# A change to a kernel

A Trainium2 kernel in Tile. Each change is traced through the code before it is run; then its result is given, and at the end why.

## The inputs

From the reference program:

~~~python
D_MODEL = 2048
BATCH = 1
SEQ = 512
DEPTH = 2
GRID_W = 64
CTX_LEN = 256
EPS = 1e-6
ROPE_BASE = 10000.0
CHUNK = 64
Q_BLOCK = 128
RET_HEADS = 4
RET_HD = 128
D_RET = RET_HEADS * RET_HD
GDN_HEADS = 4
GDN_HD = 128
D_GDN = GDN_HEADS * GDN_HD
GDN_CONV = 5
MLA_HEADS = 8
MLA_NOPE = 128
MLA_ROPE = 64
MLA_VD = 128
MLA_Q_RANK = 768
MLA_KV_RANK = 512
D_MLA = MLA_HEADS * MLA_VD
MLA_SCALE = (MLA_NOPE + MLA_ROPE) ** -0.5
D_MIX = D_RET + D_GDN + D_MLA
IN_SPLITS = (D_RET, D_RET, D_RET, D_RET,
             D_GDN, D_GDN, D_GDN, D_GDN, 2 * GDN_HEADS, 2 * GDN_HEADS,
             MLA_Q_RANK, MLA_KV_RANK, MLA_ROPE, D_MLA)
D_IN = sum(IN_SPLITS)
kernel_name = 'hybrid_ret_gdn_mla_prefix_dit'
_drawn_inputs = setup_inputs
def setup_inputs(seed: int = 0) -> dict:
    key = jax.random.key(seed)
    ks = jax.random.split(key, 20)
    f32 = jnp.float32
    def normal(k, shape, scale):
        return jax.random.normal(k, shape, f32) * scale
    def gain(k, shape):
        return 1.0 + 0.02 * jax.random.normal(k, shape, f32)
    base_decay = jnp.log(1.0 - 2.0 ** (-5.0 - jnp.arange(RET_HEADS, dtype=f32)))
    ret_log_decay = base_decay * jnp.exp(0.1 * jax.random.normal(ks[8], (DEPTH, 2, RET_HEADS), f32))
    dt = jnp.exp(jax.random.uniform(ks[10], (DEPTH, 2, GDN_HEADS), f32, math.log(1e-3), math.log(1e-1)))
    gdn_dt_bias = dt + jnp.log(-jnp.expm1(-dt))
    gdn_a_log = jnp.log(jax.random.uniform(ks[11], (DEPTH, 2, GDN_HEADS), f32, 1.0, 16.0))
    return {
        'x': normal(ks[0], (BATCH, SEQ, D_MODEL), 1.0),
        'c': normal(ks[1], (BATCH, D_MODEL), 1.0),
        'ctx': normal(ks[2], (BATCH, CTX_LEN, D_MODEL), 1.0),
        'c_ctx': normal(ks[3], (D_MODEL,), 1.0),
        'ada_w': normal(ks[4], (DEPTH, D_MODEL, 3 * D_MODEL), 0.5 * D_MODEL ** -0.5),
        'ada_b': normal(ks[5], (DEPTH, 3 * D_MODEL), 0.02),
        'norm_w': gain(ks[6], (DEPTH, D_MODEL)),
        'w_in': normal(ks[7], (DEPTH, D_MODEL, D_IN), D_MODEL ** -0.5),
        'ret_log_decay': ret_log_decay,
        'ret_norm_w': gain(ks[9], (DEPTH, RET_HD)),
        'gdn_conv_w': normal(ks[12], (DEPTH, GDN_CONV, 3 * D_GDN), GDN_CONV ** -0.5),
        'gdn_a_log': gdn_a_log,
        'gdn_dt_bias': gdn_dt_bias,
        'gdn_norm_w': gain(ks[13], (DEPTH, GDN_HD)),
        'mla_q_norm_w': gain(ks[14], (DEPTH, MLA_Q_RANK)),
        'mla_w_qb': normal(ks[15], (DEPTH, MLA_Q_RANK, MLA_HEADS * (MLA_NOPE + MLA_ROPE)), MLA_Q_RANK ** -0.5),
        'mla_kv_norm_w': gain(ks[16], (DEPTH, MLA_KV_RANK)),
        'mla_w_kvb': normal(ks[17], (DEPTH, MLA_KV_RANK, MLA_HEADS * (MLA_NOPE + MLA_VD)), MLA_KV_RANK ** -0.5),
        'w_out': normal(ks[18], (DEPTH, D_MIX, D_MODEL), D_MIX ** -0.5),
        'final_norm_w': gain(ks[19], (D_MODEL,)),
    }
def setup_inputs(seed=0):
    import zlib
    import numpy as np
    out = dict(_drawn_inputs(seed))
    spreads = {}
    factors = {'ada_b': 2.975,
     'norm_w': 8.0,
     'ret_norm_w': 8.0,
     'gdn_norm_w': 8.0,
     'mla_q_norm_w': 8.0,
     'mla_w_qb': 4.093,
     'mla_kv_norm_w': 8.0,
     'final_norm_w': 2.916}
    for name, (base, spread) in spreads.items():
        noise = np.random.default_rng([zlib.crc32(name.encode()), seed]).standard_normal(out[name].shape)
        drawn = base * np.exp(spread * noise) if base else spread * noise
        out[name] = __import__('jax').numpy.asarray(drawn.astype(out[name].dtype))
    for name, factor in factors.items():
        out[name] = (out[name] * factor).astype(out[name].dtype)
    return out
~~~

## The kernel

This version passes the check below. Parts that the changes do not touch are left out, as marked.

~~~python
import itertools
import math
from contextlib import ExitStack, contextmanager
import numpy as np
import concourse.bass as bass
import concourse.tile as tile
from concourse import mybir
from concourse._compat import with_exitstack
F32 = mybir.dt.float32
F32R = mybir.dt.float32r
F16 = mybir.dt.float16
AF = mybir.ActivationFunctionType
ALU = mybir.AluOpType
AX = mybir.AxisListType
PSUM = bass.MemoryType.PSUM
DRAM = bass.MemoryType.DRAM
P = 128
DM = 2048
NL = 512
NX = 256
NT = NL + NX
DEPTH = 2
KD = DM // P
EPS = 1e-6
GRID_W = 64
ROPE_BASE = 10000.0
HD = 128
C_RET = 0
C_GDN = 2048
C_AB = 4096
C_CQ = 4112
C_CKV = 4880
C_KR = 5392
C_MG = 5456
NCH = 6
NLEV = 7
PARTS = ((1, 1, 1), (2, 1))
RSCALE = 1024.0
def _rope_tables(dim):
    rows = NL // GRID_W
    row = np.repeat(np.arange(rows), GRID_W).astype(np.float32)
    col = np.tile(np.arange(GRID_W), rows).astype(np.float32)
    q = dim // 4
    inv = (np.float32(ROPE_BASE) ** (-np.arange(q, dtype=np.float32) / np.float32(q))).astype(np.float32)
    cos = np.zeros((dim, NL), np.float32)
    sin = np.zeros((dim, NL), np.float32)
    for half, pos in enumerate((row, col)):
        ang = inv[:, None] * pos[None, :]
        for part in range(2):
            o = half * 2 * q + part * q
            cos[o:o + q] = np.cos(ang)
            sin[o:o + q] = np.sin(ang) * (1.0 if part else -1.0)
    return cos, sin
def _consts():
    i = np.arange(P)
    r, c = i[:, None], i[None, :]
    big = np.float32(1e30)
    blocks = [np.eye(P)]
    cos_r, sin_r = _rope_tables(HD)
    cos_m, sin_m = _rope_tables(64)
    blocks.append((r <= c) * 1.0)
    blocks.append((r >= c) * 1.0)
    blocks.append(np.where(c >= r, 0.0, -big))
    blocks.append(np.where(c <= r, 0.0, -big))
    blocks.append(np.where(c < r, 0.0, big))
    blocks.append(np.where(c > r, 0.0, big))
    sel = np.zeros((P, 2))
    for g in range(4):
        for j in range(2):
            sel[32 * g + j, j] = 1.0
    blocks.append(sel)
    cst = np.concatenate(blocks, axis=1).astype(np.float32)
    lev = []
    for d in range(2):
        for n in range(NLEV):
            b = 1 << n
            same = (r // (2 * b)) == (c // (2 * b))
            hi_r, hi_c = (r % (2 * b)) >= b, (c % (2 * b)) >= b
            lev.append(same & (hi_c & ~hi_r if d == 0 else ~hi_c & hi_r))
    strip = lambda a: np.concatenate([a[32 * i:32 * i + 32, 32 * i:32 * i + 32] for i in range(4)], axis=0)
    lev = [lev[NLEV * d + n] for d in range(2) for n in (5, 6)] + [strip(lev[NLEV * d + n]) for n in range(5) for d in range(2)]
    lev = np.concatenate(lev + [r // 32 == c // 32, strip(np.eye(P))], axis=1).astype(np.float32)
    rope = np.concatenate([cos_r, sin_r], axis=1).astype(np.float32)
    ropem = np.concatenate([np.tile(cos_m, (2, 1)), np.tile(sin_m, (2, 1))], axis=1).astype(np.float32)
    delta = (np.arange(896)[None, :] - 384 - i[:, None]).astype(np.float32)
    return {"cst": cst, "lev": lev, "rope": rope, "ropem": ropem, "delta": delta}
@with_exitstack
def trunk(
    ctx: ExitStack,
    tc: tile.TileContext,
    x, c, ctxt, c_ctx, ada_w, ada_b, norm_w, w_in, ret_log_decay, ret_norm_w,
    gdn_conv_w, gdn_a_log, gdn_dt_bias, gdn_norm_w, mla_q_norm_w, mla_w_qb,
    mla_kv_norm_w, mla_w_kvb, w_out, final_norm_w,
    k_cst, k_lev, k_rope, k_ropem, k_delta,
    out,
):
    nc = tc.nc
    V, S, G, T = nc.vector, nc.scalar, nc.gpsimd, nc.tensor
    dma = nc.sync.dma_start
    const = ctx.enter_context(tc.tile_pool(name="const", bufs=1))
    lp = ctx.enter_context(tc.tile_pool(name="lp", bufs=32))
    wp = ctx.enter_context(tc.tile_pool(name="wp", bufs=2))
    wk = ctx.enter_context(tc.tile_pool(name="wk", bufs=1))
    ps = ctx.enter_context(tc.tile_pool(name="ps", bufs=1, space=PSUM))
    dr = ctx.enter_context(tc.tile_pool(name="dr", bufs=1, space=DRAM))
    def pz(name="z"):
        return ps.tile([P, 512], F32, name=name, tag="z", bufs=3)
    def pm(name="m"):
        return ps.tile([P, 1024], F32, name=name, tag="m", bufs=2)
    def pc(name="ch"):
        return ps.tile([P, 512], F32, name=name, tag="ch", bufs=1)
    def lslot(name, dt=F32R):
        return lp.tile([P, NT], dt, name=name, tag="L")
    BUFS = {"t": 4, "ev": 3, "p": 6, "d": 4, "xr": 1, "lacc": 1}
    def w_(tag, name, dt=F32, n=NT):
        return wk.tile([P, n], dt, name=name, tag=tag, bufs=BUFS[tag])
    mk = lambda name: w_("t", name)
    ev = lambda name: w_("ev", name)
    def abuf(name, n):
        return wk.tile([P, 1024], F32, name=name, tag="a", bufs=1)[:, :n]
    def hbuf(name, n, dt):
        t = wk.tile([P, 2048 // mybir.dt.size(dt)], dt, name=name, tag="h", bufs=5)
        return t[:, :n]
    XTAGS = ["ev"] * 3 + ["a", "xr", "lacc"] + ["d"] * 4 + ["p"] * 6
    def xtile(k):
        return abuf(f"xt{k}", NT) if XTAGS[k] == "a" else w_(XTAGS[k], f"xt{k}")
    S.preload_act_table_set("natural_log_exp_and_others")
    cst = const.tile([P, 7 * P + 2], F32, name="cst")
    dma(out=cst, in_=k_cst)
    blk = lambda j: cst[:, j * P:(j + 1) * P]
    ident = blk(0)
    gmask = (blk(1), blk(2))
    neg_t = (blk(3), blk(4))
    pos_s = (blk(5), blk(6))
    sel = cst[:, 7 * P:7 * P + 2]
    ones = const.tile([P, P], F32, name="ones")
    V.memset(ones, 1.0)
    one1 = const.tile([P, 1], F32, name="one1")
    V.memset(one1, 1.0)
    identk = const.tile([P, P], F32, name="identk")
    V.tensor_scalar(out=identk, in0=ident, scalar1=RSCALE, scalar2=None, op0=ALU.mult)
    ident16 = const.tile([P, P], F16, name="ident16")
    V.tensor_copy(ident16, ident)
    lev16 = const.tile([P, 992], F16, name="lev16")
    levf = lev16[:, :512].rearrange("p (d n c) -> p d n c", d=2, n=2)
    levc = lev16[:, 512:832].rearrange("p (n d c) -> p n d c", n=5, d=2)
    mask32 = lev16[:, 832:960].rearrange("p (a c) -> p a c", c=32)
    identc = lev16[:, 960:992]
    def bc_rows(name, src, n):
        t = const.tile([P, n], F32, name=name)
        G.dma_start(out=t, in_=src.partition_broadcast(P))
        return t
    ld_b = bc_rows("ld_b", ret_log_decay.rearrange("l d h -> (l d h)"), 16)
    al_b = bc_rows("al_b", gdn_a_log.rearrange("l d h -> (l d h)"), 16)
    dt_b = bc_rows("dt_b", gdn_dt_bias.rearrange("l d h -> (l d h)"), 16)
    ngx = const.tile([P, 16], F32, name="ngx")
    par = {}
    rows = lambda ap: ap.rearrange("(n p) -> n p", p=P)
    def col_params(parts, n, name):
        st = mk("pst")
        V.memset(st[:, :P], 0.0)
        o = 0
        for ap in parts:
            r = ap.shape[0] // P
            dma(out=st[o:o + r, :P], in_=rows(ap))
            o += r
        p_ = pz("pst_ps")
        T.transpose(p_[:, :P], st[:, :P], ident)
        d = const.tile([P, n], F32, name=name)
        V.tensor_copy(d, p_[:, :n])
        return d
    def load_params(l):
        par[l, 0] = col_params([ada_b[l], norm_w[l], final_norm_w], 80, f"par{l}0")
        par[l, 1] = col_params([gdn_conv_w[l].rearrange("j c -> (j c)"), mla_q_norm_w[l], mla_kv_norm_w[l],
                                ret_norm_w[l], gdn_norm_w[l]], 72, f"par{l}1")
    @contextmanager
    def prio(v):
        keep, tc.cur_priority = tc.cur_priority, v
        yield
        tc.cur_priority = keep
    def split(hi, lo, src):
        S.copy(hi, src)
        V.tensor_tensor(out=lo, in0=src, in1=hi.bitcast(F32), op=ALU.subtract)
    def load_w(segs, k0, n, m):
        with tc.high_priority():
            return load_w_(segs, k0, n, m)
    def load_w_(segs, k0, n, m):
        out_ = []
        for q0 in range(k0, k0 + n, 4):
            q = min(4, k0 + n - q0)
            raw = wp.tile([P, 4, P], F32, name="raw", tag="raw", bufs=3)
            for ap, c0, ncol in segs:
                dma(out=raw[:, :q, c0:c0 + ncol],
                    in_=ap[q0 * P:(q0 + q) * P].rearrange("(k p) c -> p k c", p=P))
            wh = wp.tile([P, 4, P], F32R, name="wh", tag="wh", bufs=3)
            wl = wp.tile([P, 4, P], F32R, name="wl", tag="wl", bufs=3)
            split(wh[:, :q, :m], wl[:, :q, :m], raw[:, :q, :m])
            out_ += [(wh[:, j, :m], wl[:, j, :m]) for j in range(q)]
        return out_
    def pmm(ws, xs, k0, nk, m, zl, zc, zc_open=True):
        ins = None
        for j, (wh, wl) in enumerate(ws):
            k = k0 + j
            xh, xl = xs[k]
            for w, xx, first, last in ((wh, xh, True, False), (wh, xl, False, False), (wl, xh, False, True)):
                st, sp = first and k == 0, last and k == nk - 1
                T.matmul(zl[:m], lhsT=w, rhs=xx[:, NX:], start=st, stop=sp)
                if zc is not None:
                    i = T.matmul(zc[:m, :NX], lhsT=w, rhs=xx[:, :NX], start=st and zc_open, stop=sp and zc_open)
                    ins = ins or i.ins
        return ins
    def proj(segs, xs, m, need_ctx, ticks=False):
        nk = len(xs)
        zl = pz("zl")
        zc = pz("zc") if need_ctx else None
        if not ticks:
            for k0 in range(0, nk, 8):
                n = min(8, nk - k0)
                pmm(load_w(segs, k0, n, m), xs, k0, nk, m, zl, zc)
            return zl, zc
        ws = load_w(segs, 0, 8, m)
        first = pmm(ws, xs, 0, nk, m, zl, zc)
        job = ada_job(zc, first)
        ws = load_w(segs, 8, 8, m)
        pmm(ws[:6], xs, 8, nk, m, zl, zc)
        if job:
            next(job)
        pmm(ws[6:], xs, 14, nk, m, zl, zc)
        if job:
            next(job)
        return zl, zc
    FIRST = (C_KR, C_GDN, C_GDN + 512, C_GDN + 1024)
    ready = {}
    spare = []
    def in_segs(l, c0):
        if c0 == C_KR:
            return [(w_in[l][:, C_KR:C_KR + 64], 0, 64), (w_in[l][:, C_AB:C_AB + 16], 64, 16)], 80
        return [(w_in[l][:, c0:c0 + P], 0, P)], P
    def first_groups(l, produce, pri=0):
        hs = []
        za, zb, zc2 = pm("f1"), pm("f2"), pz("zc2")
        zs = [(pz("zl"), zc2[:, :NX]), (pz("zl"), zc2[:, NX:] if l < DEPTH - 1 else None),
              (za[:, :512], zb[:, :NX]), (za[:, 512:], zb[:, NX:512])]
        spare.append(zb[:, 512:])
        owner = (1, 2) if l < DEPTH - 1 else (0, 2)
        for qd in range(4):
            hs += produce(qd)
            for i in (1, 0, 2, 3) if qd < 3 else (0, 1, 3, 2):
                segs, m = in_segs(l, FIRST[i])
                with prio(pri + (1000 * qd + 50 * i if pri else 0)):
                    ws = load_w_(segs, 4 * qd, 4, m)
                pmm(ws, hs, 4 * qd, KD, m, *zs[i], i in owner)
        for c0, z in zip(FIRST, zs):
            ready[l, c0] = z
        return hs
    def pair_groups(l, cols, hs, need_ctx):
        zs = [pz("zl") for _ in cols]
        zc = pz("zc2") if need_ctx else None
        zs = [(z, zc[:, i * NX:(i + 1) * NX] if need_ctx else None) for i, z in enumerate(zs)]
        for qd in range(4):
            for i in (0, 1) if qd < 3 else (1, 0):
                segs, m = in_segs(l, cols[i])
                pmm(load_w(segs, 4 * qd, 4, m), hs, 4 * qd, KD, m, *zs[i], i == 0)
        for c0, z in zip(cols, zs):
            ready[l, c0] = z
    def proj_in(l, c0, hs, need_ctx):
        if (l, c0) in ready:
            return ready.pop((l, c0))
        segs, m = in_segs(l, c0)
        return proj(segs, hs, m, need_ctx, True)
    def evac(dst, zl, zc, m=P, scale=1.0):
        S.activation(out=dst[:m, NX:NT], in_=zl[:m], func=AF.Copy, scale=scale)
        if zc is not None:
            S.activation(out=dst[:m, 0:NX], in_=zc[:m, :NX], func=AF.Copy, scale=scale)
    def rsqrt(v, y, t):
        S.activation(out=y, in_=v, func=AF.Ln)
        S.activation(out=y, in_=y, func=AF.Exp, scale=-0.5)
        S.activation(out=t, in_=y, func=AF.Square)
        V.tensor_tensor(out=t, in0=t, in1=v, op=ALU.mult)
        V.tensor_scalar(out=t, in0=t, scalar1=-0.5, scalar2=1.5, op0=ALU.mult, op1=ALU.add)
        V.tensor_tensor(out=v, in0=y, in1=t, op=ALU.mult)
    def colsum(sq, lo):
        m = pm("ss")
        T.matmul(m[:, :NL], lhsT=ones, rhs=sq[:, NX:NT], start=True, stop=True)
        if lo == 0:
            T.matmul(m[:, NL:NT], lhsT=ones, rhs=sq[:, :NX], start=True, stop=True)
        return m
    def rstd_from(m, lo, inv):
        v, y, t = mk("rv"), mk("ry"), mk("rt")
        V.tensor_scalar(out=v[:, NX:NT], in0=m[:, :NL], scalar1=inv, scalar2=EPS, op0=ALU.mult, op1=ALU.add)
        if lo == 0:
            V.tensor_scalar(out=v[:, :NX], in0=m[:, NL:NT], scalar1=inv, scalar2=EPS, op0=ALU.mult, op1=ALU.add)
        rsqrt(v[:, lo:NT], y[:, lo:NT], t[:, lo:NT])
        return v
    def sigmoid(e, src):
        S.activation(out=e, in_=src, func=AF.Abs)
        S.activation(out=e, in_=e, func=AF.Exp, scale=-1.0)
        S.activation(out=e, in_=e, func=AF.Ln, bias=one1[:e.shape[0]])
        V.scalar_tensor_tensor(out=e, in0=src, scalar=0.0, in1=e, op0=ALU.min, op1=ALU.subtract)
        S.activation(out=e, in_=e, func=AF.Exp)
    def silu_mul(dst, src, e):
        sigmoid(e, src)
        V.tensor_tensor(out=dst, in0=src, in1=e, op=ALU.mult)
    gate_d = [[dr.tile([P, NT], F32, name=f"gate_d{l}_{j}") for j in range(16)] for l in range(DEPTH)]
    mix_d = [[dr.tile([P, NT], F32, name=f"mix_d{l}_{j}") for j in range(16)] for l in range(DEPTH)]
    x_d = [[dr.tile([P, NT], F32, name=f"x_d{l}_{j}") for j in range(KD)] for l in range(DEPTH)]
    cq_d = [[dr.tile([P, NT], F32, name=f"cq_d{l}_{j}") for j in range(10)] for l in range(DEPTH)]
    rs_d = [[dr.tile([P, NT], F32, name=f"rs_d{l}_{j}") for j in range(2)] for l in range(DEPTH)]
    ret_d = [[[dr.tile([P, NT], F32, name=f"ret_d{l}_{h}_{w}") for w in range(3)] for h in range(4)] for l in range(DEPTH)]
    kr_d = [dr.tile([64, NT], F32, name=f"kr_d{l}") for l in range(DEPTH)]
    cs32 = const.tile([P, KD, 32], F32, name="cs32")
    ada_t = [const.tile([P, 48, 2], F32, name=f"ada_t{l}") for l in range(DEPTH)]
    s1 = [const.tile([P, KD, 2], F32, name=f"s1_{l}") for l in range(DEPTH)]
    def prep_c():
        cc = col_params([c[0], c_ctx], 32, "cc")
        silu_mul(cc, cc, mk("sile")[:, :32])
        V.memset(cs32, 0.0)
        for j in range(2):
            V.tensor_copy(cs32[:, :, j], cc[:, 16 * j:16 * j + 16])
    def ada_finish(l, n0, n, e, alloc):
        q = alloc("ada_q")
        for j in range(n):
            T.matmul(q[:, 2 * j:2 * j + 2], lhsT=e[j // 2][:, (j % 2) * P:(j % 2 + 1) * P], rhs=sel, start=True, stop=True)
        V.tensor_tensor(out=ada_t[l][:, n0:n0 + n, :],
                        in0=q[:, :2 * n].rearrange("p (a b) -> p a b", b=2),
                        in1=par[l, 0][:, n0:n0 + n].unsqueeze(2).to_broadcast([P, n, 2]), op=ALU.add)
        if 16 <= n0 < 32:
            k0 = n0 - 16
            V.tensor_scalar(out=s1[l][:, k0:k0 + n, :], in0=ada_t[l][:, n0:n0 + n, :],
                            scalar1=1.0, scalar2=None, op0=ALU.add)
            V.tensor_tensor(out=s1[l][:, k0:k0 + n, :], in0=s1[l][:, k0:k0 + n, :],
                            in1=par[l, 0][:, 48 + k0:48 + k0 + n].unsqueeze(2).to_broadcast([P, n, 2]), op=ALU.mult)
    def ada_early(l, s, ring, alloc):
        z = alloc("ada")
        for k in range(KD):
            raw = next(ring)
            ld = dma(out=raw, in_=ada_w[l, k * P:(k + 1) * P, s * 512:(s + 1) * 512])
            g = k % 4
            T.matmul(z[32 * g:32 * g + 32], lhsT=cs32[:, k, :], rhs=raw,
                     start=k < 4, stop=k >= 12, tile_position=(0, 32 * g))
        es = []
        for j in range(2):
            es.append(wp.tile([P, 256], F32, name="ada_e", tag="ada_e", bufs=2))
            S.copy(es[j], z[:, 256 * j:256 * j + 256])
        ada_finish(l, 4 * s, 4, es, alloc)
        return ld
    ada_state = {}
    raw_alloc = [lambda: wp.tile([P, 2, 256], F32, name="araw", tag="raw", bufs=3)]
    def ada_quad(l, s, qd, z, start, own):
        for j in range(2):
            raw = raw_alloc[0]()
            k0 = (4 * qd + 2 * j) * P
            dma(out=raw, in_=ada_w[l, k0:k0 + 2 * P, s * 256:(s + 1) * 256].rearrange("(k p) c -> p k c", p=P))
            for i in range(2):
                g = 2 * j + i
                T.matmul(z[32 * g:32 * g + 32], lhsT=cs32[:, 4 * qd + g, :], rhs=raw[:, i, :],
                         start=start, stop=own and qd % 2 == 1, tile_position=(0, 32 * g))
    ada_jobs = iter([(0, s, q) for s in range(16, 24) for q in (0, 2)] +
                    [(1, s, q) for s in range(24) for q in (0, 2)])
    def ada_run(job, zc, first):
        l, s, qd = job
        z = pz("ada")[:, :256] if zc is None else zc[:, NX:]
        for i in range(2):
            if zc is None:
                ada_quad(l, s, qd + i, z, i == 0, True)
            else:
                with tc.issue_after(first):
                    ada_quad(l, s, qd + i, z, False, False)
            yield
        if qd == 0:
            ada_state[0] = wp.tile([P, 256], F32, name="ada_e", tag="ada_e", bufs=2)
            S.copy(ada_state[0], z)
        else:
            e = ada_state[0]
            V.tensor_tensor(out=e, in0=e, in1=z, op=ALU.add)
            ada_state[1] = (l, 2 * s, 2, [e], pz)
        yield
    def ada_job(zc, first):
        if 1 in ada_state:
            ada_finish(*ada_state.pop(1))
        job = next(ada_jobs, None)
        if job:
            it = ada_run(job, zc, first)
            next(it)
            return it
    def sq_acc(acc, first, src, lo, alloc=mk):
        if first:
            S.activation(out=acc[:, lo:NT], in_=src, func=AF.Square)
        else:
            t = alloc("sq")
            S.activation(out=t[:, lo:NT], in_=src, func=AF.Square)
            V.tensor_tensor(out=acc[:, lo:NT], in0=acc[:, lo:NT], in1=t[:, lo:NT], op=ALU.add)
    def make_h(l, k, xk, rstd):
        t = mk("hx")
        V.tensor_tensor(out=t, in0=xk, in1=rstd, op=ALU.mult)
        for a, b, j in ((NX, NT, 0), (0, NX, 1)):
            S.activation(out=t[:, a:b], in_=t[:, a:b], func=AF.Identity,
                         scale=s1[l][:, k, j:j + 1], bias=ada_t[l][:, k, j:j + 1])
        hh, hl = lslot(f"hh{k}"), lslot(f"hl{k}")
        split(hh, hl, t)
        return hh, hl
    def start():
        prep_c()
        xn = []
        for qd in range(4):
            for i in range(NCH):
                src = ctxt[0, i * P:(i + 1) * P] if i < 2 else x[0, (i - 2) * P:(i - 1) * P]
                n = lp.tile([P, 512], F32, name="xn", tag="L")
                dma(out=n, in_=src[:, qd * 512:(qd + 1) * 512])
                xn.append(n)
        bufs = [lp.tile([P, 512], F32, name=f"ar{i}", tag="L") for i in range(8)]
        bufs += [hbuf(f"ar{8 + i}", 512, F32) for i in range(5)]
        wide = itertools.cycle(bufs + [lp.tile([P, 512], F32, name=f"ar{13 + i}", tag="L") for i in range(8)])
        ring = itertools.cycle(bufs)
        load_params(0)
        ssq = const.tile([P, NCH, 4], F32, name="ssq")
        xt = []
        for k in range(KD):
            m = pm("xtp")
            for i in range(NCH):
                T.transpose(m[:, i * P:(i + 1) * P], xn[6 * (k // 4) + i][:, (k % 4) * P:(k % 4 + 1) * P], ident)
            t = xtile(k)
            (V.tensor_copy if k % 4 else S.copy)(t, m[:, :NT])
            xt.append(t)
            if k % 4 == 3:
                for i in range(NCH):
                    n = xn[6 * (k // 4) + i]
                    S.activation(out=n, in_=n, func=AF.Square, accum_out=ssq[:, i, k // 4:k // 4 + 1])
        v, y, t = (const.tile([P, NCH], F32, name=f"st{i}") for i in range(3))
        V.tensor_reduce(out=v, in_=ssq, op=ALU.add, axis=AX.X)
        V.tensor_scalar(out=v, in0=v, scalar1=1.0 / DM, scalar2=EPS, op0=ALU.mult, op1=ALU.add)
        rsqrt(v, y, t)
        dg, rstd = mk("dg"), mk("rstd")
        for i in range(NCH):
            V.tensor_scalar(out=dg[:, i * P:(i + 1) * P], in0=ident, scalar1=v[:, i:i + 1], scalar2=None, op0=ALU.mult)
        m = pm("rb")
        for a, b in ((0, 512), (512, NT)):
            T.matmul(m[:, a:b], lhsT=ones, rhs=dg[:, a:b], start=True, stop=True)
        V.tensor_copy(rstd, m[:, :NT])
        def produce(qd):
            with prio(base + 1000 * qd):
                src = wide if qd < 2 else ring
                ada_early(0, qd, src, pc)
                ld[0] = ada_early(0, 4 + qd, src, lambda name: spare[0])
            return [make_h(0, k, xt[k], rstd) for k in range(4 * qd, 4 * qd + 4)]
        ld = [None]
        base = tc.cur_priority
        tc.cur_priority = base + 8000
        hs = first_groups(0, produce, base + 700)
        with tc.issue_after(ld[0].ins):
            for k in (0, 1, 2, 10, 11, 12, 13, 14, 15, 6, 7, 8, 9, 3, 4, 5):
                dma(out=x_d[0][k], in_=xt[k])
        for o, w in ((0, 512), (512, 480)):
            lv = mk("lv")
            dma(out=lv[:, :w], in_=k_lev[:, o:o + w])
            V.tensor_copy(lev16[:, o:o + w], lv[:, :w])
        S.activation(out=ngx, in_=al_b, func=AF.Exp)
        V.tensor_scalar(out=ngx, in0=ngx, scalar1=-1.0, scalar2=None, op0=ALU.mult)
        load_params(1)
        return hs
    def phase_a(l, hs):
        last = l == DEPTH - 1
        parB = par[l, 1]
        if True:
            pt = lambda name, dt=F32: w_("p", name, dt)
            dt_ = lambda name, dt=F32: w_("d", name, dt)
            xr_ = lambda name, dt: w_("xr", name, dt)
            h16 = lambda name: hbuf(name, NT, F16)
            sm = lambda name, shape: wk.tile(shape, F32, name=name, tag=name, bufs=1)
            c6 = lambda ap: ap[:, :NT].rearrange("p (n c) -> p n c", c=P)
            c4 = lambda ap: ap[:, :NT].rearrange("p (n a c) -> p n a c", a=4, c=32)
            def gate(c0, j):
                lo_ctx = not last
                zl, zc = proj_in(l, (c0), hs, lo_ctx)
                z, e = ev("gz"), ev("ge")
                lo = 0 if lo_ctx else NX
                evac(z, zl, zc)
                silu_mul(z[:, lo:], z[:, lo:], e[:, lo:])
                dma(out=gate_d[l][j][:, lo:], in_=z[:, lo:])
            accs = {}
            def latent(c0, j, need_ctx):
                kind = 0 if j < 6 else 1
                zl, zc = proj_in(l, (c0), hs, need_ctx)
                e = ev("ce")
                lo = 0 if need_ctx else NX
                evac(e, zl, zc)
                if kind not in accs:
                    accs[kind] = w_("lacc", "lacc")
                    sq_acc(accs[kind], True, e[:, lo:], lo)
                else:
                    sq_acc(accs[kind], False, e[:, lo:], lo, ev)
                dma(out=cq_d[l][j][:, lo:], in_=e[:, lo:])
                if j == 5 or j == 9:
                    n = 768 if kind == 0 else 512
                    r = rstd_from(colsum(accs[kind], lo), lo, 1.0 / n)
                    dma(out=rs_d[l][kind][:, lo:], in_=r[:, lo:NT])
            tiny = lambda name: wk.tile([P, NCH], F32, name=name, tag=name, bufs=2)
            def token_rstd(src, c0, sq, fill_v):
                ss, y, t = tiny("nss"), tiny("nry"), tiny("nrt")
                for n in range(c0, NCH):
                    S.activation(out=sq[:, n * P:(n + 1) * P], in_=src[:, n * P:(n + 1) * P], func=AF.Square,
                                 accum_out=ss[:, n:n + 1])
                fill_v(ss[:, c0:])
                rsqrt(ss[:, c0:], y[:, c0:], t[:, c0:])
                return ss
            def turn(dst, src, c0):
                for n in range(c0, NCH):
                    T.transpose(dst[:, n * P:(n + 1) * P], src[:, n * P:(n + 1) * P], ident)
            def scale_tokens(dst, src, r, c0):
                V.tensor_tensor(out=c6(dst)[:, c0:], in0=c6(src)[:, c0:],
                                in1=r[:, c0:].unsqueeze(2).to_broadcast([P, NCH - c0, P]), op=ALU.mult)
            def mean_eps(ss):
                V.tensor_scalar(out=ss, in0=ss, scalar1=1.0 / HD, scalar2=EPS, op0=ALU.mult, op1=ALU.add)
            def out_norm(o, lo, wcol, j, fill_v=mean_eps):
                c0 = lo // P
                g = mk("og")
                dma(out=g[:, lo:NT], in_=gate_d[l][j][:, lo:])
                sq = mk("osq")
                r = token_rstd(o, c0, sq, fill_v)
                scale_tokens(sq, o, r, c0)
                m = pm("ot")
                turn(m, sq, c0)
                V.scalar_tensor_tensor(out=g[:, lo:NT], in0=m[:, lo:NT], scalar=wcol, in1=g[:, lo:NT],
                                       op0=ALU.mult, op1=ALU.mult)
                dma(out=mix_d[l][j][:, lo:], in_=g[:, lo:NT])
            def kr_ab():
                zl, zc = proj_in(l, C_KR, hs, True)
                e = ev("kre")
                evac(e, zl, zc, 80)
                dma(out=kr_d[l], in_=e[0:64])
                m = pm("abp")
                for n in range(NCH):
                    T.transpose(m[:, 16 * n:16 * n + 16], e[64:80, n * P:(n + 1) * P], ident[64:80, 64:80])
                ab = sm("ab", [P, NCH, 16])
                V.tensor_copy(ab, m[:, :96].rearrange("p (n c) -> p n c", c=16))
                a, b = ab[:, :, 0:8], ab[:, :, 8:16]
                sh = [P, NCH, 8]
                bcst = lambda t: t[:, 8 * l:8 * l + 8].unsqueeze(1).to_broadcast(sh)
                V.tensor_tensor(out=a, in0=a, in1=bcst(dt_b), op=ALU.add)
                u, w, g, be = sm("sp_u", sh), sm("sp_w", sh), sm("gg", sh), sm("beta", sh)
                V.tensor_scalar(out=u, in0=a, scalar1=-1.0, scalar2=None, op0=ALU.mult)
                V.tensor_tensor(out=u, in0=u, in1=a, op=ALU.min)
                S.activation(out=u, in_=u, func=AF.Exp)
                V.tensor_scalar(out=w, in0=u, scalar1=1.0, scalar2=None, op0=ALU.add)
                S.activation(out=g, in_=w, func=AF.Ln)
                V.tensor_scalar(out=be, in0=w, scalar1=-1.0, scalar2=None, op0=ALU.add)
                V.tensor_tensor(out=u, in0=u, in1=be, op=ALU.subtract)
                V.reciprocal(w, w)
                V.tensor_tensor(out=u, in0=u, in1=w, op=ALU.mult)
                V.tensor_tensor(out=g, in0=g, in1=u, op=ALU.add)
                V.tensor_scalar(out=a, in0=a, scalar1=0.0, scalar2=None, op0=ALU.max)
                V.tensor_tensor(out=g, in0=g, in1=a, op=ALU.add)
                V.tensor_tensor(out=g, in0=g, in1=bcst(ngx), op=ALU.mult)
                S.activation(out=be, in_=b, func=AF.Exp, scale=-1.0)
                V.tensor_scalar(out=be, in0=be, scalar1=1.0, scalar2=None, op0=ALU.add)
                V.reciprocal(be, be)
                gcol, glast = sm("gcol", sh), sm("glast", sh)
                m2 = pm("gcp")
                for d in range(2):
                    T.matmul(m2[:, 48 * d:48 * d + 48], lhsT=gmask[d], rhs=g.rearrange("p n c -> p (n c)"),
                             start=True, stop=True)
                T.matmul(m2[:, 512:560], lhsT=ones, rhs=g.rearrange("p n c -> p (n c)"), start=True, stop=True)
                for d in range(2):
                    V.tensor_copy(gcol[:, :, 4 * d:4 * d + 4],
                                  m2[:, 48 * d:48 * d + 48].rearrange("p (n c) -> p n c", c=8)[:, :, 4 * d:4 * d + 4])
                V.tensor_copy(glast, m2[:, 512:560].rearrange("p (n c) -> p n c", c=8))
                egl, ekd, nbe = sm("egl", sh), sm("ekd", sh), sm("nbe", sh)
                S.activation(out=egl, in_=glast, func=AF.Exp)
                V.tensor_tensor(out=ekd, in0=glast, in1=gcol, op=ALU.subtract)
                S.activation(out=ekd, in_=ekd, func=AF.Exp)
                S.activation(out=nbe, in_=gcol, func=AF.Exp)
                V.tensor_scalar(out=nbe, in0=nbe, scalar1=-1.0, scalar2=None, op0=ALU.mult)
                return g, be, gcol, egl, ekd, nbe
            def conv_in(dst, c0, grp, need_ctx):
                zl, zc = proj_in(l, c0, hs, need_ctx)
                z = ev("cz")
                lo = 0 if need_ctx else NX
                evac(z, zl, zc)
                y = mk("cy")
                w = lambda j: parB[:, 12 * j + grp:12 * j + grp + 1]
                S.activation(out=y[:, lo:NT], in_=z[:, lo:NT], func=AF.Copy, scale=w(2))
                for j in (0, 1, 3, 4):
                    o = j - 2
# ... lines 584 to 591 left out
            def gdn_head(h, gs):
# ... lines 593 to 650 left out
                A = [abuf("A0", NT), pt("A1")]
                A16 = w_("xr", "A16", F16, 2 * NT)
                A16 = [A16[:, :NT], A16[:, NT:]]
                m = pm("kkp")
# ... lines 655 to 670 left out
                for d in both:
                    V.tensor_tensor(out=c4(Ab[d]), in0=c4(A16[d]), in1=mask32.unsqueeze(1).to_broadcast([P, NCH, 4, 32]), op=ALU.mult)
                cc = h16("vt")
                Xc, vc = cc[:, :384], cc[:, 384:]
                e4 = lambda ap: ap.rearrange("p (d n c) -> p d n c", d=2, c=32)
                spread = lambda dst, src: V.tensor_tensor(
# ... lines 677 to 697 left out
                for n_ in range(2):
# ... lines 699 to 708 left out
                    for d in both:
                        mx = ps.tile([P, 2048], F16, name="xtp16", tag="m", bufs=2)
# ... lines 711 to 716 left out
                for _ in range(2):
                    R = [None] * 2
                    for d in both:
# ... lines 720 to 722 left out
                        R[d] = h16("R")
                        V.scalar_tensor_tensor(out=c6(R[d]), in0=c6(m), scalar=-RSCALE, in1=bc(identk),
                                               op0=ALU.mult, op1=ALU.add)
                        m = pm("xrp")
# ... lines 727 to 735 left out
                small = lambda name, tag, bufs: wk.tile([P, P], F32, name=name, tag=tag, bufs=bufs)
# ... lines 737 to 777 left out
            def ret_raw(h, which):
                need = which > 0 or not last
                lo = 0 if need else NX
                zl, zc = proj_in(l, C_RET + 512 * which + h * P, hs, need)
                z = ev("rw")
                evac(z, zl, zc, scale=HD ** -0.5 if which == 1 else 1.0)
                dma(out=ret_d[l][h][which][:, lo:], in_=z[:, lo:])
            def ret_head(h):
# ... lines 786 to 831 left out
                for i in range(NCH):
                    sl = slice(i * P, (i + 1) * P)
                    cc = i < 2 and not last
                    w = NT if cc else NL
                    s_ = pm("rs_")
                    for a, b, st, sp in ((kh, qh, True, False), (kh, ql, False, False), (kl, qh, False, True)):
                        T.matmul(s_[:, :NL], lhsT=a[:, sl], rhs=b[:, NX:], start=st, stop=sp)
                        if cc:
                            T.matmul(s_[:, NL:NT], lhsT=a[:, sl], rhs=b[:, :NX], start=st, stop=sp)
                    p_ = mk("rp")
                    if i < 2:
                        V.tensor_tensor(out=p_[:, :NL], in0=s_[:, :NL], in1=tb2[:, P - P * i:P - P * i + NL], op=ALU.mult)
                    else:
                        o = 384 - P * (i - 2)
                        V.tensor_tensor(out=p_[:, :NL], in0=s_[:, :NL], in1=tb[:, o:o + NL], op=ALU.mult)
                    if cc:
                        o = 384 - P * i
                        V.tensor_tensor(out=p_[:, NL:NT], in0=s_[:, NL:NT], in1=tb[:, o:o + NX], op=ALU.mult)
                    ph, pl = dt_("ph", F32R), dt_("pl", F32R)
                    split(ph[:, :w], pl[:, :w], p_[:, :w])
                    for a, b, st, sp in ((vh, ph, True, False), (vh, pl, False, False), (vl, ph, False, True)):
                        T.matmul(acc[:, :NL], lhsT=a[:, sl], rhs=b[:, :NL], start=st and i == 0, stop=sp and i == NCH - 1)
                        if cc:
                            T.matmul(acc[:, NL:NT], lhsT=a[:, sl], rhs=b[:, NL:NT], start=st and i == 0, stop=sp and i == 1)
                o = mk("ro")
                S.copy(o[:, NX:], acc[:, :NL])
# ... lines 858 to 876 left out
    def phase_b(l):
# ... lines 878 to 880 left out
        SC = (128 + 64) ** -0.5
        if True:
            sm = lambda name, shape: wk.tile(shape, F32, name=name, tag=name, bufs=4)
# ... lines 884 to 901 left out
            def rope_apply(z):
                r = mk("rt")
                for b in range(8):
                    dma(out=r[16 * b:16 * b + 16, :NL], in_=z[16 * (b ^ 1):16 * (b ^ 1) + 16, NX:])
                V.tensor_tensor(out=r[:, :NL], in0=r[:, :NL], in1=rope[:, NL:], op=ALU.mult)
                V.tensor_tensor(out=z[:, NX:], in0=z[:, NX:], in1=rope[:, :NL], op=ALU.mult)
                V.tensor_tensor(out=z[:, NX:], in0=z[:, NX:], in1=r[:, :NL], op=ALU.add)
# ... lines 909 to 917 left out
            def up_rope(h):
# ... lines 919 to 927 left out
                for e in range(2):
                    own, other = slice(64 * e, 64 * e + 64), slice(64 - 64 * e, 128 - 64 * e)
                    st = w_("d", "qr", F32R)
                    S.copy(st[own, qlo:], z[own, qlo:])
                    V.tensor_tensor(out=st[other, qlo:], in0=zs[other, qlo:], in1=hs_[other, qlo:].bitcast(F32), op=ALU.subtract)
                    qrope[h + e] = st
            def up_part(h, part):
                seg, xs, need = ((wq[:, h * 192:h * 192 + P], cq, not last), (wkv[:, h * 256:h * 256 + P], ckv, True),
# ... lines 936 to 949 left out
            def scores(h, qs, width, m, off):
                (qh, ql), (kh, kl) = heads[h][:2]
                segs = [(off, 0, 256)] if width == 256 else [(0, NX, 512), (512, 0, 256)]
                ops = ((qh, kh), (qh, kl), (ql, kh), (qrope[h], krh), (qrope[h], krl))
                for i, (a, b) in enumerate(ops):
                    for po, ko, n in segs:
                        T.matmul(m[:, po:po + n], lhsT=a[:, qs], rhs=b[:, ko:ko + n], start=i == 0, stop=i == len(ops) - 1)
            def softmax(src, dst):
                mx, sm_, rc = sm("mx", [P, 1]), sm("sm_", [P, 1]), sm("rc", [P, 1])
                V.tensor_reduce(out=mx, in_=src, op=ALU.max, axis=AX.X)
                V.tensor_scalar(out=mx, in0=mx, scalar1=-SC, scalar2=None, op0=ALU.mult)
                S.activation(out=dst, in_=src, func=AF.Exp, bias=mx, scale=SC, accum_out=sm_)
                V.reciprocal(rc, sm_)
                V.tensor_scalar(out=dst, in0=dst, scalar1=rc, scalar2=None, op0=ALU.mult)
            probs, outs = {}, {}
            def first_half(h, u):
                if u == 0:
                    g, res, acc = ev("g"), ev("res"), pc("oacc")
                    dma(out=g[:, qlo:], in_=gate_d[l][8 + h][:, qlo:])
                    outs[h] = (g, res, acc)
# ... lines 970 to 1033 left out
    def phase_c(l, res):
# ... lines 1035 to 1049 left out
        for k in range(KD):
# ... lines 1051 to 1062 left out
            if last:
# ... lines 1064 to 1067 left out
                for i in range(4):
                    if k % 6 == 0:
                        nat[i, k // 6] = w_(("p", "p", "d")[k // 6] if i < 3 or k // 6 == 2 else ("ev", "ev")[k // 6],
                                            f"nat{i}_{k // 6}")
                    o = nat[i, k // 6][:, (k % 6) * P:(k % 6 + 1) * P]
# ... lines 1073 to 1079 left out
        v, y, t = (wk.tile([P, 4], F32, name=n, tag=n, bufs=1) for n in ("fv", "fy", "ft"))
# ... lines 1081 to 1095 left out
_INS = ['x', 'c', 'ctx', 'c_ctx', 'ada_w', 'ada_b', 'norm_w', 'w_in', 'ret_log_decay', 'ret_norm_w',
        'gdn_conv_w', 'gdn_a_log', 'gdn_dt_bias', 'gdn_norm_w', 'mla_q_norm_w', 'mla_w_qb',
        'mla_kv_norm_w', 'mla_w_kvb', 'w_out', 'final_norm_w']
_OUTS = [((1, 512, 2048), 'float32')]
def kernel(**inputs):
# ... lines 1101 to 1108 left out
    for name, a in feed.items():
        arrays[f"in_{name}_dram"] = a
        args.append(nc.dram_tensor(f"in_{name}_dram", a.shape, _mybir.dt.from_np(a.dtype), kind="ExternalInput").ap())
    for i, (shape, dtype) in enumerate(_OUTS):
        dt = _mybir.dt.from_np(np.dtype(dtype))
        args.append(nc.dram_tensor(f"out_{i}_dram", shape, dt, kind="ExternalOutput").ap())
# ... lines 1115 to 1120 left out
~~~

## The check

Each version is built for the chip and then run in the instruction-level simulator with its race detector on. The run must end, and the outputs must be finite and agree with the reference within bounds. A version can fail by a data race, a semaphore race, a deadlock, NaN or inf, wrong values, a read of memory that it has not written, or a refusal by the build. The simulator fills memory that was never written with NaN and refuses most reads of bytes that still belong to an earlier tile. Tile gives a tile its slot at its first write; tiles of one tag take their slots in the order in which the code first writes them, while other ready work may be reordered; a deadlock over slots is found when the kernel is built. The race detector takes semaphore waits and drains, with what follows from them, as order. Queue order serves between TensorE's matmuls and transposes, except in the row-tile case below; on another engine it does not order a compute instruction's write after an earlier compute instruction's read, whatever the distance. It also counts as data races, when nothing orders them, two engines on one PSUM bank and 32-partition quadrant, reads included; two matmuls from different row tiles of one tiling mode into one bank and quadrant; and two Pool instructions in which different Q7 cores both read or both write the same 16 partitions, the cores being counted from each operand's start partition. A wait on an engine's compute instruction covers its earlier compute instructions. Most reads of SBUF or PSUM bytes last written under another tensor's name are refused, padding included.

## Change 1, to the kernel above

~~~diff
--- before.py
+++ after.py
@@ -137,7 +137,7 @@
     V.memset(ones, 1.0)
     one1 = const.tile([P, 1], F32, name="one1")
     V.memset(one1, 1.0)
-    identk = const.tile([P, P], F32, name="identk")
+    identk = const.tile([P, P], F16, name="identk")
     V.tensor_scalar(out=identk, in0=ident, scalar1=RSCALE, scalar2=None, op0=ALU.mult)
     ident16 = const.tile([P, P], F16, name="ident16")
     V.tensor_copy(ident16, ident)
@@ -156,7 +156,7 @@
     ngx = const.tile([P, 16], F32, name="ngx")
     par = {}
     rows = lambda ap: ap.rearrange("(n p) -> n p", p=P)
-    def col_params(parts, n, name):
+    def col_params(parts, n, name, alloc=None):
         st = mk("pst")
         V.memset(st[:, :P], 0.0)
         o = 0
@@ -166,7 +166,7 @@
             o += r
         p_ = pz("pst_ps")
         T.transpose(p_[:, :P], st[:, :P], ident)
-        d = const.tile([P, n], F32, name=name)
+        d = alloc(name)[:, :n] if alloc else const.tile([P, n], F32, name=name)
         V.tensor_copy(d, p_[:, :n])
         return d
     def load_params(l):
@@ -193,7 +193,7 @@
                 dma(out=raw[:, :q, c0:c0 + ncol],
                     in_=ap[q0 * P:(q0 + q) * P].rearrange("(k p) c -> p k c", p=P))
             wh = wp.tile([P, 4, P], F32R, name="wh", tag="wh", bufs=3)
-            wl = wp.tile([P, 4, P], F32R, name="wl", tag="wl", bufs=3)
+            wl = wp.tile([P, 4, P], F32R, name="wl", tag="wl", bufs=4)
             split(wh[:, :q, :m], wl[:, :q, :m], raw[:, :q, :m])
             out_ += [(wh[:, j, :m], wl[:, j, :m]) for j in range(q)]
         return out_
@@ -312,7 +312,7 @@
     ada_t = [const.tile([P, 48, 2], F32, name=f"ada_t{l}") for l in range(DEPTH)]
     s1 = [const.tile([P, KD, 2], F32, name=f"s1_{l}") for l in range(DEPTH)]
     def prep_c():
-        cc = col_params([c[0], c_ctx], 32, "cc")
+        cc = col_params([c[0], c_ctx], 32, "cc", mk)
         silu_mul(cc, cc, mk("sile")[:, :32])
         V.memset(cs32, 0.0)
         for j in range(2):
@@ -413,7 +413,8 @@
         wide = itertools.cycle(bufs + [lp.tile([P, 512], F32, name=f"ar{13 + i}", tag="L") for i in range(8)])
         ring = itertools.cycle(bufs)
         load_params(0)
-        ssq = const.tile([P, NCH, 4], F32, name="ssq")
+        stat = mk("stat")
+        ssq = stat[:, :24].rearrange("p (a b) -> p a b", b=4)
         xt = []
         for k in range(KD):
             m = pm("xtp")
@@ -426,7 +427,7 @@
                 for i in range(NCH):
                     n = xn[6 * (k // 4) + i]
                     S.activation(out=n, in_=n, func=AF.Square, accum_out=ssq[:, i, k // 4:k // 4 + 1])
-        v, y, t = (const.tile([P, NCH], F32, name=f"st{i}") for i in range(3))
+        v, y, t = (stat[:, 24 + 6 * i:30 + 6 * i] for i in range(3))
         V.tensor_reduce(out=v, in_=ssq, op=ALU.add, axis=AX.X)
         V.tensor_scalar(out=v, in0=v, scalar1=1.0 / DM, scalar2=EPS, op0=ALU.mult, op1=ALU.add)
         rsqrt(v, y, t)
~~~

### Trace

1. Hunks in order.
   - `identk` changes from F32 to F16, same [128,128] shape. It is written by one `V.tensor_scalar`.
   - `col_params` gains `alloc`. With it, `d` is `alloc(name)[:, :n]` instead of a const tile.
   - `wl` goes from 3 to 4 buffers of 2048 bytes per partition in pool `wp`. `wh` and `raw` stay at 3.
   - `prep_c` passes `mk`, so `cc` becomes a tag "t" tile (4 slots of 3072 bytes) of which 32 columns are used.
   - `ssq` becomes columns 0..23 of a tag "t" tile `stat`.
   - `v, y, t` become columns 24..29, 30..35 and 36..41 of `stat`.

2. `identk`: is the value still exact? The write is `in0=ident, scalar1=RSCALE`, giving 0 or 1024.0. 1024 is 2^10 and below 65504, so fp16 holds both values exactly. The Vector engine computes in fp32 and converts on output.

3. `identk` as an operand: the printed reader is `V.scalar_tensor_tensor(out=c6(R[d]), in0=c6(m), scalar=-RSCALE, in1=bc(identk), ...)`. `in0` is PSUM fp32, `in1` is now SBUF fp16 and the output is SBUF fp16. Only one tensor input is in PSUM, and both full-height operands start at partition 0. Stream elements are converted to fp32 on read, so `-1024*m + 1024` is computed from the same numbers. `bc` itself is left out, but a broadcast view does not depend on element size when steps count elements. Other uses in left-out lines cannot be seen. No numeric difference results from the printed reader.

4. `cc`: who writes its bytes first? `V.tensor_copy(d, p_[:, :n])` with n = 32 writes all 32 columns of the new tile. `silu_mul(cc, cc, mk("sile")[:, :32])` then reads exactly those, `e` is written by `AF.Abs` before it is read, and the last multiply runs in place elementwise. `V.tensor_copy(cs32[:, :, j], cc[:, 16*j:16*j+16])` reads columns 0..15 and 16..31. Nothing past column 31 is read. `one1[:e.shape[0]]` is still 128 rows.

5. Does `cc` in tag "t" outlive its slot? First writes under "t" run: `pst` (c), `cc`, `sile`, `pst` (params 0,0), `pst` (params 0,1), `stat`, `dg`, `rstd`, then the `hx` tiles. Live during `prep_c` are `pst` until its transpose, then `cc` and `sile`. The fourth tile takes the last slot. The fifth needs one released, and the first `pst` is released by its transpose, which depends only on its own DMAs and a z bank. `cc` has no reader after the two copies into `cs32`, and `par` tiles still come from `const` because `load_params` passes no `alloc`. No cycle here.

6. `stat` slot: its first write is the square at k = 3, i = 0, `accum_out=ssq[:, 0, 0:1]`. It needs a slot from an earlier `pst`, `cc` or `sile`. None of those waits for anything in the k loop: `pst` waits for DMA and PE transpose, and `cc` for Scalar and Vector work written earlier. Inside the k loop, `xtile` uses only "ev", "a", "xr", "lacc", "d" and "p", never "t". So `stat` gets its slot.

7. After the loop: `dg, rstd = mk("dg"), mk("rstd")`. Live tiles are `stat` (read through `v[:, i:i+1]` while `dg` is built), `dg` and `rstd`: three of four slots. `stat` ends at the sixth `dg` piece and `dg` at the `rb` matmuls. `rstd` stays through all sixteen `make_h` calls, leaving three slots for `hx`, each released by its `split`. Do the priorities in `produce` or `first_groups` reverse anything? `ada_early` and `load_w_` use no "t" tile, and tiles of one tag take their slots in the order in which the code first writes them, so `stat` waits for no later tile.

8. `ssq` indices: `stat[:, :24].rearrange("p (a b) -> p a b", b=4)` gives a = 6, b = 4. First trip k = 3: columns 4*i+0, i.e. 0,4,...,20. Middle k = 7: 1,5,...,21. Last k = 15: 3,7,...,23. All 24 columns are written before `V.tensor_reduce(out=v, in_=ssq, axis=AX.X)`, which reads [128,6,4] and writes [128,6] at columns 24..29.

9. `v, y, t` ranges: i = 0 gives 24:30, i = 1 gives 30:36, i = 2 gives 36:42, disjoint and below 768. In `rsqrt`, `y` is written by Ln from `v`, `t` by Square from `y`, and then `v` from `y` and `t`. Each read has its write. The generator is unpacked at once, so `i` is not stale. The earlier `t` naming an x tile is already in `xt`. Sharing one tile can only add dependencies, not drop one: accesses to overlapping bytes remain tracked under that tile. The stale contents of the recycled slot do not matter: every column read has been written under `stat`.

10. `wl` with four slots: each `load_w_` call writes one `wh` and one `wl` per quartet. In `proj`, `load_w(segs, 0, 8, m)` holds two of each, and `load_w(segs, 8, 8, m)` takes two more. `wh` with three slots still waits on the release of the first quartet by earlier matmuls. An additional `wl` slot only removes a wait. Does any later reader depend on matching slot numbers? `out_` pairs tile objects, not addresses, so no.

11. Space. Printed sizes before the change: `lp` 32*3072 = 98304; `wp` 3*2048*3 + 2*1024 = 20480; `wk` big tags 12288+9216+18432+12288+3072+3072+4096+10240 = 72704; const with 32-byte padding about 11776; printed small tiles about 2784. Sum 206048 against about 208 KiB. The change adds 2048 for `wl` and removes 256 (`identk`), 128 (`cc`), 96 (`ssq`) and 96 (`st0..2`), a net of +1472. The sum becomes 207520, leaving about 5,300 bytes for the left-out tiles, such as the [P,P] `small` ones at 512 bytes each with unseen buffer counts. The total cannot be completed. The printed lines show no overflow, though the margin is limited.

12. Weighing. The riskiest new access is the `stat` tile in a four-slot rotating tag that must stay live until `dg` is made. Step 7's count of three live tiles closes it. `identk` in fp16 is exact. What is left is the unseen small-tile space under a growth of 1472 bytes, a possible build refusal but not one shown. The forecast is that the version passes.

Verdict before the run: it passes the check (chance of passing: 82 in 100).

### Result

The version passed the check.

## Why change 1 passed

A near version deadlocked:

~~~text
DeadlockException: Deadlock detected!
Tile stat_349 (needed by I-386, InstActivation from kernel.py::429) is waiting for a slot of tag 'ev' of pool 'wk' (bufs=3); all of that tag's slots are held by xt0_357, xt1_366, xt2_375.
Tile ar13_321 (needed by I-570, InstDMACopy from kernel.py::337) is waiting for a slot of tag 'L' of pool 'lp' (bufs=32); all of that tag's slots are held by ar0_308, ar1_309, ar2_310, ar3_311, ar4_312, ar5_313, ar6_314, ar7_315, xn_260, xn_262, xn_264, xn_266, xn_268, xn_270, xn_272, xn_274, xn_276, xn_278, xn_280, xn_282, xn_284, xn_286, xn_288, xn_290, xn_292, xn_294, xn_296, xn_298, xn_300, xn_302, xn_304, xn_306.
[cut]
~~~

From that version to this one:

~~~diff
--- before.py
+++ after.py
@@ -189,10 +189,10 @@
         for q0 in range(k0, k0 + n, 4):
             q = min(4, k0 + n - q0)
-            raw = wp.tile([P, 4, P], F32, name="raw", tag="raw", bufs=4)
+            raw = wp.tile([P, 4, P], F32, name="raw", tag="raw", bufs=3)
             for ap, c0, ncol in segs:
                 dma(out=raw[:, :q, c0:c0 + ncol],
                     in_=ap[q0 * P:(q0 + q) * P].rearrange("(k p) c -> p k c", p=P))
             wh = wp.tile([P, 4, P], F32R, name="wh", tag="wh", bufs=3)
-            wl = wp.tile([P, 4, P], F32R, name="wl", tag="wl", bufs=3)
+            wl = wp.tile([P, 4, P], F32R, name="wl", tag="wl", bufs=4)
             split(wh[:, :q, :m], wl[:, :q, :m], raw[:, :q, :m])
             out_ += [(wh[:, j, :m], wl[:, j, :m]) for j in range(q)]
@@ -346,5 +346,5 @@
         return ld
     ada_state = {}
-    raw_alloc = [lambda: wp.tile([P, 2, 256], F32, name="araw", tag="raw", bufs=4)]
+    raw_alloc = [lambda: wp.tile([P, 2, 256], F32, name="araw", tag="raw", bufs=3)]
     def ada_quad(l, s, qd, z, start, own):
         for j in range(2):
@@ -414,5 +414,5 @@
         ring = itertools.cycle(bufs)
         load_params(0)
-        stat = ev("stat")
+        stat = mk("stat")
         ssq = stat[:, :24].rearrange("p (a b) -> p a b", b=4)
         xt = []
~~~

The riskiest edit moves `ssq`, `v`, `y` and `t` from `const` into one rotating tile. By the code, `BUFS` gives "t" four slots and "ev" three, and `XTAGS` puts xt0, xt1 and xt2 in "ev".

The task's rule decides the case: a tile takes its slot at its first write. `stat` is first written by `accum_out=ssq[:, i, k // 4:k // 4 + 1]` at k = 3, after the first writes of xt0 to xt2.

With `stat = ev("stat")`, those three tiles hold every "ev" slot. They are read by `make_h`, which needs `rstd`. That comes through `dg` and `v` from `stat`, so the wait closes a cycle. The message prints exactly this: stat_349 waits on 'ev', held by xt0_357, xt1_366 and xt2_375. The second entry, ar13_321 waiting on 'L', is likely a consequence: 24 `xn` tiles and eight `ar` tiles fill the 32 slots, and the squares of `xn` need `stat`.

With `stat = mk("stat")` no x tile uses the tag. The earlier holders, `pst`, `cc` and `sile`, finish without `stat`. Then `stat`, `dg` and `rstd` need three of four slots. The const `ssq` before the change needed no rotating slot at all. The fp16 `identk` holds 0 and 1024 exactly.

On a chip. No chip run of this version is shown, and a pass in the simulator leaves that open.

The trace in hindsight. The forecast was right. Step 6 decided it: `xtile` never uses "t", and no earlier holder depends on the k loop. Step 7 adds the count of three live tiles.

Step 5 is false where it says the release "depends only on its own DMAs and a z bank": the transpose also needs `V.memset(st[:, :P], 0.0)` and `ident`, loaded by the `cst` DMA. Neither depends on `stat`, so the conclusion stands.

Step 11's sums recount correctly: 206048, then +1472 to 207520, with about 5,300 bytes left. It rested on left-out tiles, and the passing build settles that space doubt. Step 3 rested on left-out `bc` and unseen readers of `identk`; the pass settles them for the check only.

To carry over. When a const tile is moved into a rotating tag, list which tiles hold that tag's slots at the new tile's first write, and check that at least one slot is free or held by a tile that can be released before the new tile, or any later tile of that tag, is written.
